# A change to a kernel

A Trainium2 kernel in raw Bass. Each change is traced through the code before it is run; then its result is given, and at the end why.

## The inputs

From the reference program:

~~~python
D_MODEL = 2048
BATCH = 1
SEQ = 256
DEPTH = 2
N_MIXERS = 2
EPS = 1e-6
CHUNK = 128
GMLP_WIDTH = D_MODEL
GMLP_GROUP = 128
GMLP_GROUPS = GMLP_WIDTH // GMLP_GROUP
HEAD_DIM = 128
HEADS_PER_GROUP = D_MODEL // 256
DILATION_CONFIGS = ((128, 1), (512, 4), (2048, 16))
N_DIL = len(DILATION_CONFIGS)
ATTN_WIDTH = HEADS_PER_GROUP * HEAD_DIM
QKV_WIDTH = 3 * N_DIL * ATTN_WIDTH
ROT_DIM = HEAD_DIM // 4
ROPE_THETA = 500000.0
FFN_DIM = 5632
CONV_WIDTH = 3
kernel_name = "hybrid_gmlp_dilated_attn_convffn"
_drawn_inputs = setup_inputs
def setup_inputs(seed: int = 0) -> dict:
    key = jax.random.key(seed)
    ks = jax.random.split(key, 24)
    n_a = (DEPTH + 1) // 2
    n_b = DEPTH // 2
    f32 = jnp.float32
    def dense(k, shape, fan_in):
        return jax.random.normal(k, shape, f32) * (fan_in ** -0.5)
    def gain(k, shape):
        return 1.0 + 0.02 * jax.random.normal(k, shape, f32)
    return {
        "x": jax.random.normal(ks[0], (BATCH, SEQ, D_MODEL), f32),
        "a_ln": gain(ks[1], (n_a, D_MODEL)),
        "a_w_in": dense(ks[2], (n_a, D_MODEL, 2 * GMLP_WIDTH), D_MODEL),
        "a_sgu_ln_g": gain(ks[3], (n_a, GMLP_WIDTH)),
        "a_sgu_ln_b": 0.02 * jax.random.normal(ks[4], (n_a, GMLP_WIDTH), f32),
        "a_w_s": dense(ks[5], (n_a, GMLP_GROUPS, CHUNK, CHUNK), CHUNK),
        "a_b_s": gain(ks[6], (n_a, GMLP_GROUPS, CHUNK)),
        "a_w_out": dense(ks[7], (n_a, GMLP_WIDTH, D_MODEL), GMLP_WIDTH),
        "b_ln": gain(ks[8], (n_b, D_MODEL)),
        "b_w_qkv": dense(ks[9], (n_b, D_MODEL, QKV_WIDTH), D_MODEL),
        "b_w_o": dense(ks[10], (n_b, ATTN_WIDTH, D_MODEL), ATTN_WIDTH),
        "ffn_ln": gain(ks[11], (DEPTH, D_MODEL)),
        "ffn_w_gate": dense(ks[12], (DEPTH, D_MODEL, FFN_DIM), D_MODEL),
        "ffn_w_up": dense(ks[13], (DEPTH, D_MODEL, FFN_DIM), D_MODEL),
        "ffn_conv_w": dense(ks[14], (DEPTH, CONV_WIDTH, FFN_DIM), CONV_WIDTH),
        "ffn_conv_b": 0.02 * jax.random.normal(ks[15], (DEPTH, FFN_DIM), f32),
        "ffn_w_down": dense(ks[16], (DEPTH, FFN_DIM, D_MODEL), FFN_DIM),
        "final_ln": gain(ks[17], (D_MODEL,)),
    }
def setup_inputs(seed=0):
    import zlib
    import numpy as np
    out = dict(_drawn_inputs(seed))
    spreads = {}
    factors = {'a_ln': 3.035,
     'a_sgu_ln_g': 7.091,
     'a_sgu_ln_b': 6.998,
     'a_b_s': 4.583,
     'b_ln': 8.0,
     'ffn_ln': 3.277,
     'ffn_conv_b': 4.669,
     'final_ln': 2.82}
    for name, (base, spread) in spreads.items():
        noise = np.random.default_rng([zlib.crc32(name.encode()), seed]).standard_normal(out[name].shape)
        drawn = base * np.exp(spread * noise) if base else spread * noise
        out[name] = __import__('jax').numpy.asarray(drawn.astype(out[name].dtype))
    for name, factor in factors.items():
        out[name] = (out[name] * factor).astype(out[name].dtype)
    return out
~~~

## The kernel

This version passes the check below. Parts that the changes do not touch are left out, as marked.

~~~python
from contextlib import ExitStack
import numpy as np
import concourse.bass as bass
from concourse import mybir
F32 = mybir.dt.float32
F32R = mybir.dt.float32r
BF16 = mybir.dt.bfloat16
ACT = mybir.ActivationFunctionType
ALU = mybir.AluOpType
AX_X = mybir.AxisListType.X
P = 128
S = 256
D = 2048
KT = D // P
FFN = 5632
FB = FFN // P
HEADS = 8
# ... lines 18 to 26 left out
UT = 8
RING = 4
AHEAD = 2
UC = UT * P
# ... lines 31 to 37 left out
V_BLOCKS = HEADS * GROUPS // V_TILES
# ... lines 39 to 41 left out
U_VLAST = U_HEADS + HEADS * HEAD_UNITS
U_WO = U_VLAST + V_UNITS
U_F1 = U_WO + KT * HEADS // UT
# ... lines 45 to 50 left out
P_QKV = P_D0 + KT // 2
HEAD_PAIRS = GROUPS
P_WO = P_QKV + HEADS * HEAD_PAIRS
# ... lines 54 to 59 stand in the diff
BLOCK_UNITS = KT * 4 // UT
SKEW = 32
LINE = 256
LAST_UNITS = FB * 4 // UT
ENDING = RING
# ... lines 65 to 75 left out
NORM_PAIRS = KT // 2
def pair_of(j):
    return bass.ds(2 * j, 2)
def one(c):
    return bass.ds(c, 1)
def gx_step(j):
    return 19 + 2 * j if j < NORM_PAIRS - 1 else 33
def wait_pos(eng, semaphore, value):
    if not isinstance(value, int) or value > 0:
        eng.wait_ge(semaphore, value)
# ... lines 86 to 91 left out
def trunk(nc, w_stream, x_t, gain_d, vecs_d, ln_row, ws_t, bs_row, mask_d, rope_d, fin_row, out):
    with ExitStack() as ctx:
        def sb(name, shape, dt=F32):
            return ctx.enter_context(nc.sbuf_tensor(name, shape, dt))
        def sem(name):
            return ctx.enter_context(nc.semaphore(name))
        row = 2 * S * 4
        sb("lead", [P, (-(-(-nc.sbuf_base // 64) * 64) % row) // 4])
        raw = [sb(f"raw{i}", [P, UC]) for i in range(RING)]
        w_hi = [sb(f"w_hi{i}", [P, UC + LINE // 4], F32R) for i in range(RING)]
        w_lo = [sb(f"w_lo{i}", [P, UC + LINE // 4], F32R) for i in range(RING)]
# ... lines 103 to 107 left out
        X = nc.alloc_sbuf_tensor_at("X", [P, KT, 2 * S], F32R, offset=x_at)
        assert x_at % row == SKEW and arena_at % row == SKEW
        vecs = sb("vecs", [P, VECS])
        gain = sb("gain", [P, KT])
        tok_std = sb("tok_std", [P, 2])
        tok_rinv = sb("tok_rinv", [P, 2])
        v_rows = sb("v_rows", [P, 2, BLOCKS])
# ... lines 115 to 133 left out
        y_rows = sb("y_rows", [P, 2, BLOCKS])
# ... lines 135 to 142 left out
        BLK = S * 4
        V = place("V", 0, [P, 2, D])
# ... lines 145 to 147 left out
        WS = place("WS", at, [P, KT, P])
        BS = place("BS", at + 8 * BLK, [P, KT, P])
# ... lines 150 to 154 left out
        OX = place("OX", 0, [P, HEADS, 2 * S], F32R)
        at = HEADS * 2 * BLK
        QK = [place(f"QK{i}", at + i * 6 * BLK, [P, GROUPS, 2, S]) for i in range(2)]
        at += 12 * BLK
        VA = place("VA", at, [P, 2, HEADS * GROUPS * E])
        at += 2 * HEADS * GROUPS * E * 4
# ... lines 161 to 171 left out
        y_junk = nc.alloc_sbuf_tensor_at("y_junk", [P, 2, COLS], F32, offset=x_at + 2 * D * 4)
        fin_gain = nc.alloc_sbuf_tensor_at("fin_gain", [P, D], F32, offset=x_at + 3 * D * 4)
        acc = [ctx.enter_context(nc.psum_tensor(f"acc{i}", [P, 2, 2 * S], F32)) for i in range(2)]
# ... lines 175 to 186 stand in the diff
        vecs_landed = sem("vecs_landed")
        ln_landed = sem("ln_landed")
        x_landed = [sem(f"x_landed{i}") for i in range(X_LOADS)]
# ... lines 190 to 194 left out
        hi_ready = sem("hi_ready")
        lo_ready = sem("lo_ready")
# ... lines 197 to 225 left out
        v_normed = sem("v_normed")
        mixed = sem("mixed")
        mix_ready = sem("mix_ready")
# ... lines 229 to 274 left out
        def placed(tiles, slot, u, a=0, b=UC):
            at = SKEW // 4 if u < U_U or U_QKV <= u < U_HEADS or U_VLAST <= u < U_WO else 0
            return tiles[slot][:, at + a:at + b]
        def by_chunk(ap):
            return ap.rearrange("p g (n t) -> p g n t", n=2)
        def mixed_of(g):
            return V[:, :, P * g:P * (g + 1)]
        def mixed_pair(j):
            return V[:, :, 2 * P * j:2 * P * (j + 1)].rearrange("p n (g t) -> p g n t", g=2)
        def over(ap, n):
            return ap[:, None, :].broadcast_to([P, n, S])
        block = ctx.enter_context(nc.Block())
        @block.sync
        def _(sp):
            def load(u, q, slot):
# ... lines 290 to 299 stand in the diff
                load_x(i)
            sp.dma_start(vecs[:, :], vecs_d).then_inc(vecs_landed, 16)
            with sp.Fori(1, UNITS // RING) as q:
                for slot in range(RING):
                    sp.wait_ge(lo_ready, RING * q + (slot + 1 - RING))
                    load(RING * q + slot, q, slot)
            def store(t, c):
                sp.dma_start(out[P * t:P * (t + 1), COLS * c:COLS * (c + 1)], Z[:, t, COLS * c:COLS * (c + 1)])\
                    .then_inc(out_written, 16)
            for t in range(2):
                sp.wait_ge(y_out_act[t], 1)
                store(t, 1)
                sp.wait_ge(y_out_dve[t], 1)
                store(t, 3)
                sp.wait_ge(y_out_act[t], 2)
                store(t, 2)
                sp.wait_ge(y_out_dve[t], 2)
                store(t, 0)
# ... lines 318 to 323 stand in the diff
            nc.gpsimd.memset(ident[:, :], 0.0).then_inc(cleared, 1)
            pool.wait_ge(cleared, 4)
            nc.gpsimd.affine_select(out=ident[:, :], in_=ident[:, :], compare_op=ALU.not_equal, fill=1.0,
                                    base=0, pattern=[[-1, P]], channel_multiplier=1).then_inc(ident_set, 1)
            def norm_sums(n, pairs):
# ... lines 329 to 331 left out
                with pool.Fori(0, pairs) as i:
                    pool.wait_ge(squared, pairs * (n - 1) + 1 + i)
                    pool.wait_ge(ss_added, pairs * n + i)
                    nc.gpsimd.tensor_tensor(ssum[:, :], ssum[:, :], sq[:, :, :].rearrange("p a b -> p (a b)"),
                                            ALU.add).then_inc(ss_added, 1)
# ... lines 337 to 339 left out
            pool.dma_start(WS[:, :, :], ws_t).then_inc(ws_landed, 16)
            pool.wait_ge(units_done, U_V + BLOCK_UNITS + 6)
            pool.dma_start(BS[:, :, :].rearrange("p a b -> p (a b)"), bs_row.partition_broadcast(P))\
# ... lines 343 to 347 left out
            pool.wait_ge(ws_landed, 16)
            nc.gpsimd.affine_select(out=WS[:, :, :], in_=WS[:, :, :], compare_op=ALU.is_ge, fill=0.0,
# ... lines 350 to 356 stand in the diff
            norm_sums(2, KT // 2)
            pool.wait_ge(units_done, U_QKV)
# ... lines 359 to 365 left out
        def _(act):
            def split_step(first, s, rounds=0):
                c = first + s + AHEAD
                slot, q = c % RING, rounds + c // RING
                act.wait_ge(raw_landed[slot], 16 * q + 16)
                wait_pos(act, units_done, RING * rounds + (c + 1 - RING))
                nc.scalar.activation(placed(w_hi, slot, c), raw[slot][:, :], ACT.Copy).then_inc(hi_ready, 1)
            def settled():
                act.wait_ge(vecs_landed, 16)
            def high_copy(pair, s, done):
                act.wait_ge(units_done, done)
                nc.scalar.activation(hc[:, :, :], acc[s][:, :, 0:S], ACT.Copy).then_inc(hcopied, 1)
            def square_pair(n, pr):
                nc.scalar.activation(sq[:, :, :], h[:, pair_of(pr), :], ACT.Square).then_inc(squared, 1)
            def norm_pair(n, pr):
                wait_pos(act, ss_added, NORM_PAIRS * n + pr)
                settled()
                for b in range(2):
# ... lines 384 to 386 left out
                    nc.scalar.activation(to, source, ACT.Copy,
                                         scale=vecs[:, one(GAINS[n] + 2 * pr + b)]).then_inc(x_hi, 1)
                square_pair(n, pr)
            def rms(n):
                act.wait_ge(ms_ready, n + 1)
                act.wait_ge(cleared, 4)
                nc.scalar.activation(std[:, :], misc[:, 0:S], ACT.Sqrt, bias=eps[:, :]).then_inc(rms_ready, 1)
            def v_evac(c, t):
                act.wait_ge(units_done, U_V + BLOCK_UNITS * (c + 1))
                act.wait_ge(tok_rinv_ready, 1)
                nc.scalar.activation(V[:, t, COLS * c:COLS * (c + 1)], acc[c % 2][:, t, :], ACT.Gelu_apprx_tanh,
                                     scale=tok_rinv[:, t:t + 1], accum_out=v_rows[:, t, c:c + 1]).then_inc(v_gelued, 1)
            def v_square(n):
                t, half = n // 2, n % 2
                act.wait_ge(v_shift_ready, 1)
                wait_pos(act, v_squared, n)
                nc.scalar.activation(v_junk[:, :], V[:, t, D // 2 * half:D // 2 * (half + 1)], ACT.Square,
                                     bias=v_shift[:, t:t + 1], accum_out=v_squares[:, t, half:half + 1])\
                    .then_inc(v_squared, 1)
            def gelu_evac(pair, pr, stage, s, dst, done):
                if stage == 0:
                    high_copy(pair, s, done)
                if stage == 1:
                    act.wait_ge(pair_taken, pair + 1)
                    settled()
                    nc.scalar.activation(dst[:, pair_of(pr), :], gu[:, :, 2:S + 2], ACT.Gelu_apprx_tanh)\
# ... lines 413 to 416 left out
            def h_turn(n):
                act.wait_ge(h_to_turn, n + 1)
                act.wait_ge(x_ready, 4 * KT)
                act.wait_ge(squared, 3 * NORM_PAIRS)
# ... lines 421 to 428 left out
            def y_out(t):
                act.wait_ge(y_biased, 1)
                act.wait_ge(y_squared, 2 * BLOCKS - 1 + t)
# ... lines 432 to 434 left out
                for c in (1, 2):
                    at = Z[:, t, COLS * c:COLS * (c + 1)]
                    nc.scalar.activation(at, at, ACT.Copy, scale=fin_rinv[:, t:t + 1]).then_inc(y_out_act[t], 1)
            def ffn_evac(layer, pair, j, stage, s, done):
# ... lines 439 to 452 left out
                if stage == 3:
                    act.wait_ge(hid_made, f + 1)
                    settled()
                    nc.scalar.activation(hid[layer][:, j, 0:S], hidden[:, :], ACT.Copy).then_inc(hid_hi, 1)
            def ffn(layer, u0, p0, ud, pd):
                if layer == 0:
                    rms(1)
                else:
# ... lines 461 to 468 left out
                    for s in range(4, 12):
# ... lines 470 to 472 left out
                        for n in (0, 1) if s == 4 else (s - 3,):
                            if n < NORM_PAIRS:
# ... lines 475 to 489 left out
            def last_down():
                for s in range(4, BLOCKS * LAST_UNITS):
# ... lines 492 to 494 left out
                        y_square(s // LAST_UNITS - 1, s % LAST_UNITS)
                nc.scalar.activation(tsum[:, 0, 0:1], eps[:, :], ACT.Sqrt).then_inc(rms_ready, 1)
# ... lines 497 to 516 stand in the diff
            for s in range(X_LOADS - AHEAD, BLOCKS * BLOCK_UNITS + 4):
                split_step(U_V, s)
                for i in SQUARED_AT.get(s, ()):
                    wait_pos(act, ss_added, i - 1)
                    nc.scalar.activation((tsum, hc)[i % 2][:, :, :], h[:, pair_of(i), :], ACT.Square)\
                        .then_inc(x_squared, 1)
                if s == BLOCK_UNITS + 5:
                    rms(0)
                    nc.scalar.activation(tok_std[:, :], misc[:, S:S + 2], ACT.Sqrt, bias=eps[:, :]).then_inc(tok_rms, 1)
# ... lines 526 to 528 left out
                for c in range(1, BLOCKS):
                    if s in (BLOCK_UNITS * (c + 1), BLOCK_UNITS * (c + 1) + 1):
                        v_evac(c, s - BLOCK_UNITS * (c + 1))
                if s == BLOCKS * BLOCK_UNITS + 3:
                    v_square(0)
            for k in range(4, KT * KT // UT + 4):
# ... lines 535 to 544 left out
                for jg in range(NORM_PAIRS):
                    if k == gx_step(jg):
                        act.wait_ge(gated, jg + 1)
                        act.wait_ge(v_normed, 2 * BLOCKS)
                        nc.scalar.activation(GX[:, pair_of(jg), 0:S], U[:, pair_of(jg), :], ACT.Copy).then_inc(gx_hi, 1)
# ... lines 550 to 560 left out
            def va_evac(b, done):
                act.wait_ge(units_done, done)
                act.wait_ge(tok_rinv_ready, 2)
                nc.scalar.activation(VA[:, 0, COLS * b:COLS * (b + 1)], acc[b % 2][:, 0, :], ACT.Copy,
                                     scale=tok_rinv[:, 0:1]).then_inc(va_ready[0], 1)
            def evac(h_, m, stage):
                pair, par = P_QKV + HEAD_PAIRS * h_ + m, h_ % 2
                if stage == 0:
                    act.wait_ge(units_done, U_HEADS + HEAD_UNITS * h_ + 4 * (m + 1))
                    act.wait_ge(pair_summed, pair)
                    nc.scalar.activation(hc[:, :, :], acc[(pair - P_QKV + 1) % 2][:, :, 0:S], ACT.Copy).then_inc(hcopied, 1)
                if stage == 1:
# ... lines 573 to 576 left out
                    nc.scalar.activation(swap[0:HALF, :, :], QK[par][2 * HALF:3 * HALF, m, :, :], ACT.Copy)\
                        .then_inc(swapped, 1)
                    nc.scalar.activation(swap[2 * HALF:3 * HALF, :, :], QK[par][0:HALF, m, :, :], ACT.Copy)\
                        .then_inc(swapped, 1)
            def softmax_exp(h_):
                for t, (a, b, _) in enumerate(score_parts):
# ... lines 583 to 585 left out
            def p_turn(h_):
                act.wait_ge(p_turned, h_ + 1)
                for a, b, c in score_parts:
                    nc.scalar.activation(pt[h_ % 2][:, a:b], sc_flat[:, c:c + b - a], ACT.Copy).then_inc(pt_ready, 1)
            def head_out(h_):
                act.wait_ge(attended, h_ + 1)
                settled()
                nc.scalar.activation(by_parity(OX[:, h_, 0:S]), parities(out_ps[h_ % 2]), ACT.Copy).then_inc(o_hi, 1)
            def head_step(h_, t):
                last = h_ - 1
# ... lines 596 to 602 stand in the diff
                    if t == (8 if h_ < HEADS else 7):
                        p_turn(last)
                if h_ < HEADS and t >= 4 and t % 4 < 2:
                    evac(h_, t // 4 - 1, t % 4)
            for s in range(4, (V_BLOCKS - 1) * V_UNITS):
                split_step(U_QKV, s)
                if s == 6:
                    rms(2)
                    nc.scalar.activation(tok_std[:, :], misc[:, S:S + 2], ACT.Sqrt, bias=eps[:, :]).then_inc(tok_rms, 1)
                if s >= V_UNITS and s % V_UNITS == 0:
                    va_evac(s // V_UNITS - 1, U_QKV + s)
            for h_ in range(HEADS):
# ... lines 615 to 619 left out
            for t in range(V_UNITS):
                split_step(U_VLAST, t)
                head_step(HEADS, t)
            last = HEADS - 1
            va_evac(V_BLOCKS - 1, U_WO)
            split_step(U_WO, 0)
            head_out(last - 1)
            split_step(U_WO, 1)
            head_out(last)
# ... lines 629 to 639 left out
        def _(dve):
            def split_step(first, s, rounds=0):
                c = first + s + AHEAD
                slot = c % RING
                dve.wait_ge(hi_ready, RING * rounds + c + 1)
                nc.vector.tensor_tensor(placed(w_lo, slot, c), raw[slot][:, :], placed(w_hi, slot, c), ALU.subtract)\
                    .then_inc(lo_ready, 1)
            def sum_pair(pair, s, added):
                dve.wait_ge(hcopied, pair + 1 - added)
                nc.vector.tensor_tensor(tsum[:, :, :], hc[:, :, :], acc[s][:, :, S:2 * S], ALU.add)\
# ... lines 650 to 657 left out
            def x_low(n, pr):
                for b in range(2):
                    dve.wait_ge(x_hi, KT * n + 2 * pr + b + 1)
                    to, source, high = X[:, 2 * pr + b, S:2 * S], h[:, 2 * pr + b, :], X[:, 2 * pr + b, 0:S]
                    if n == 2:
                        to, source, high = parities(to), by_parity(source), parities(high)
                    nc.vector.scalar_tensor_tensor(to, source, vecs[:, one(GAINS[n] + 2 * pr + b)], high,
                                                   ALU.mult, ALU.subtract).then_inc(x_ready, 1)
# ... lines 666 to 672 left out
            def add_to_h(blocks_, source, done, summed, halves):
                dve.wait_ge(units_done, done)
                to = tsum[:, 0:source.shape[1], :]
                nc.vector.tensor_tensor(to, h[:, blocks_, :], source[:, :, 0:S], ALU.add).then_inc(half_added, 1)
                dve.wait_ge(half_added, halves + 1)
                nc.vector.tensor_tensor(h[:, blocks_, :], to, source[:, :, S:2 * S], ALU.add).then_inc(pair_summed, 1)
            def residual(n, pair, pr, s, done):
                add_to_h(pair_of(pr), acc[s][:, :, :], done, pair, NORM_PAIRS * (n - 1) + pr)
            def ffn_evac(layer, pair, j, stage, s):
# ... lines 682 to 685 left out
                if stage == 1:
                    dve.wait_ge(tap2, f + 1)
                    nc.vector.scalar_tensor_tensor(conv[:, :], gu[:, 0, 1:S + 1], vecs[:, one(cv + FB + j)], conv[:, :],
                                                   ALU.mult, ALU.add).then_inc(tap1, 1)
                    dve.wait_ge(tap1, f + 1)
                    nc.vector.scalar_tensor_tensor(conv[:, :], gu[:, 0, 0:S], vecs[:, one(cv + j)], conv[:, :],
                                                   ALU.mult, ALU.add).then_inc(tap0, 1)
# ... lines 693 to 726 left out
            def y_add(c, t):
                if c < BLOCKS - 1 or t:
# ... lines 729 to 731 left out
                dve.wait_ge(h_turned, NORM_PAIRS)
                nc.vector.tensor_tensor(turned_h(t, c), by_tile(acc[c % 2][:, t, :]), turned_h(t, c), ALU.add)\
# ... lines 734 to 739 left out
            def y_out(t):
# ... lines 741 to 743 left out
                c = BLOCKS - 1
# ... lines 745 to 749 left out
            def last_down():
                for s in range(4, BLOCKS * LAST_UNITS):
# ... lines 752 to 759 left out
                    if s == BLOCKS * LAST_UNITS - 3:
                        dve.wait_ge(y_squared, 2 * (BLOCKS - 1))
                        nc.vector.reduce_sum(y_part[:, :], y_rows[:, :, 0:BLOCKS - 1], AX_X).then_inc(y_parted, 1)
                        dve.wait_ge(y_parted, 1)
                        nc.vector.tensor_scalar(y_bias[:, :], y_part[:, :], 1.0 / D, EPS, ALU.mult, ALU.add)\
                            .then_inc(y_biased, 1)
                for t in range(2):
                    y_add(BLOCKS - 1, t)
# ... lines 768 to 770 left out
            nc.vector.memset(warm_b[:, :], 0.0).then_inc(warm_set, 1)
            dve.wait_ge(gain_landed, 16)
            def first_low(kt):
# ... lines 774 to 788 stand in the diff
            for s in range(X_LOADS - AHEAD, BLOCKS * BLOCK_UNITS + 4):
                split_step(U_V, s)
                for i in SQUARED_AT.get(s, ()):
# ... lines 792 to 795 left out
                    nc.vector.tensor_tensor(ssum[:, :], ssum[:, :], source[:, :, :].rearrange("p a b -> p (a b)"),
                                            ALU.add).then_inc(ss_added, 1)
# ... lines 798 to 801 left out
                if s == BLOCKS * BLOCK_UNITS + 2:
                    dve.wait_ge(v_gelued, 2 * BLOCKS)
# ... lines 804 to 806 left out
            def v_norm(c, t):
                at = V[:, t, COLS * c:COLS * (c + 1)]
                dve.wait_ge(ln_landed, 32)
                nc.vector.scalar_tensor_tensor(at, at, v_shift[:, t:t + 1], ln_gain[:, COLS * c:COLS * (c + 1)],
                                               ALU.add, ALU.mult).then_inc(v_gained, 1)
# ... lines 812 to 823 stand in the diff
                                        GX[:, pair_of(jg), 0:S], ALU.subtract).then_inc(gx_ready, 1)
            for k in range(4, KT * KT // UT + 4):
                j = k // 4 - 1
                if k == 32:
# ... lines 828 to 834 stand in the diff
                split_step(U_U, k)
                if k % 4 == 0 and k < 32:
# ... lines 837 to 840 left out
                if k == 8:
                    dve.wait_ge(v_std_ready, 1)
                    nc.vector.reciprocal(v_rinv[:, :], v_std[:, :]).then_inc(v_rinv_ready, 1)
# ... lines 844 to 852 stand in the diff
            for s in range(4, 12):
                split_step(U_AO, s)
# ... lines 855 to 869 left out
            def evac(h_, m, stage):
                pair, par = P_QKV + HEAD_PAIRS * h_ + m, h_ % 2
                if stage == 0:
                    dve.wait_ge(hcopied, pair + 1 - ADDED_QKV)
                    nc.vector.tensor_tensor(tsum[:, :, :], hc[:, :, :], acc[(pair - P_QKV + 1) % 2][:, :, S:2 * S], ALU.add)\
# ... lines 875 to 878 left out
                if stage == 1:
# ... lines 880 to 883 left out
                    nc.vector.tensor_tensor(swap[0:rows, :, :], swap[0:rows, :, :],
                                            rope[0:rows, 1, None, :].broadcast_to([rows, 2, S]), ALU.mult)\
                        .then_inc(rope_sin, 1)
                    nc.vector.tensor_tensor(QK[par][0:rows, m, :, :], QK[par][0:rows, m, :, :],
                                            rope[0:rows, 0, None, :].broadcast_to([rows, 2, S]), ALU.mult)\
# ... lines 889 to 891 left out
                    nc.vector.tensor_tensor(QK[par][0:rows, m, :, :], QK[par][0:rows, m, :, :], swap[0:rows, :, :],
                                            ALU.add).then_inc(roped, 1)
            def mask_scores(h_):
                dve.wait_ge(mask_landed, 16)
                dve.wait_ge(scored, h_ + 1)
                for a, b, c in score_parts:
                    nc.vector.scalar_tensor_tensor(sm[:, a:b], sc_flat[:, c:c + b - a], float(E) ** -0.5, mask[:, a:b],
                                                   ALU.mult, ALU.add).then_inc(masked, 1)
                for t, (a, b, _) in enumerate(score_parts):
                    dve.wait_ge(masked, 2 * h_ + t + 1)
                    nc.vector.reduce_max(nmax[:, t:t + 1], sm[:, a:b], AX_X, negate=True).then_inc(maxed, 1)
            def normalize(h_):
# ... lines 904 to 906 left out
                for t, (a, b, _) in enumerate(score_parts):
                    nc.vector.tensor_scalar(sm[:, a:b], sm[:, a:b], rrec[:, t:t + 1], None, ALU.mult)\
                        .then_inc(normed, 1)
            def head_out(h_):
                dve.wait_ge(o_hi, h_ + 1)
                nc.vector.tensor_tensor(by_parity(OX[:, h_, S:2 * S]), parities(out_ps[h_ % 2]), by_parity(OX[:, h_, 0:S]),
                                        ALU.subtract).then_inc(o_ready, 1)
            def head_step(h_, t):
                last = h_ - 1
# ... lines 916 to 922 stand in the diff
                    if t == 5:
                        normalize(last)
                if h_ < HEADS and t >= 4 and t % 4 < 2:
# ... lines 926 to 935 left out
            for h_ in range(HEADS):
# ... lines 937 to 941 left out
            for t in range(V_UNITS):
                split_step(U_VLAST, t)
                head_step(HEADS, t)
            last = HEADS - 1
            va_evac(V_BLOCKS - 1, U_WO)
            split_step(U_WO, 0)
            head_out(last - 1)
            split_step(U_WO, 1)
            head_out(last)
# ... lines 951 to 963 left out
        def _(pe):
            def multiply(u, slot, tiles, needs=None):
                pe.wait_ge(lo_ready, u + 1)
                for n, (bank, moving, kt, first, last) in enumerate(tiles):
                    if needs:
                        needs(kt)
                    hi = w_hi[slot][:, n * P:(n + 1) * P]
                    lo = w_lo[slot][:, n * P:(n + 1) * P]
                    nc.tensor.matmul(bank, hi, moving[:, kt, :], start=first, stop=False)
                    op = nc.tensor.matmul(bank[:, S:2 * S], lo, moving[:, kt, 0:S], start=False, stop=last)
# ... lines 974 to 978 left out
            def token_unit(u, slot, pair_set, moving, k0, k_tiles, needs=None, half=None):
                if half is None:
# ... lines 981 to 987 stand in the diff
                    hi, lo = (placed(w, slot, u, COLS * j, COLS * (j + 1)) for w in (w_hi, w_lo))
                    for t in range(2):
# ... lines 990 to 995 left out
            def two_pairs(u, pair, moving, k_tiles, needs=None, after=None):
                per = 2 * k_tiles // UT
                for n in range(2 * per):
                    if n % per == 0:
                        wait_pos(pe, pair_summed, pair + n // per - 1)
                    multiply(u + n, n % RING, tiles_of(n // per, moving, k_tiles, n % per),
# ... lines 1002 to 1004 left out
            def mean_square(n):
                pe.wait_ge(ss_added, NORM_PAIRS * (n + 1))
                for b in range(2):
                    op = nc.tensor.matmul(misc[:, 0:S], mean_w[:, :], ssum[:, b * S:(b + 1) * S],
                                          start=(b == 0), stop=(b == 1))
                op.then_inc(ms_ready, 1)
            def token_mean_square(n, part):
                pe.wait_ge(ss_added, NORM_PAIRS * (n + 1))
                for t in range(2):
                    for b in range(2):
                        nc.tensor.matmul(misc[:, S + t:S + t + 1], part(b, t), mean_w[:, 0:1], start=(b == 0), stop=(b == 1))
            def normed_ready(n):
                return lambda kt: pe.wait_ge(x_ready, KT * n + kt + 1)
            def pairs_by_depth(u, pair, moving, needs, n=None, ms_at=5):
                for k in range(FIRST):
# ... lines 1020 to 1022 left out
                    multiply(u + k, k % RING, [(acc[p][:, b, :], moving, kt, kt == 0, kt == KT - 1)
# ... lines 1024 to 1027 left out
            def product(u0, p0, pairs, moving, k_tiles, needs, n=None, ms_at=3, deep=False, turn=None):
# ... lines 1029 to 1033 left out
                per = 4 * k_tiles // UT
                if turn:
                    two_pairs(u0 + per, p0 + 2, moving, k_tiles, None, turn)
# ... lines 1037 to 1042 stand in the diff
                                             h[:, 2 * n + k // 2, P * (k % 2):P * (k % 2 + 1)], ident[:, :])
                op.then_inc(h_to_turn, 1)
            def last_down():
                pe.wait_ge(hid_ready, FB * 2)
                for c in range(BLOCKS):
# ... lines 1048 to 1052 left out
                    for n in range(LAST_UNITS - (ENDING if c == BLOCKS - 1 else 0)):
# ... lines 1054 to 1056 left out
                        token_unit(u0 + n, (u0 + n) % RING, c % 2, hid[1], 2 * n, FB, needs)
                c = BLOCKS - 1
                for t in range(2):
                    for n in range(LAST_UNITS - ENDING, LAST_UNITS):
                        u = U_D1 + LAST_UNITS * c + n
                        slot = u % RING
                        pe.wait_ge(lo_ready, u + 1)
                        for j in range(2):
                            kt = 2 * n + j
                            hi, lo = w_hi[slot][:, COLS * j:COLS * (j + 1)], w_lo[slot][:, COLS * j:COLS * (j + 1)]
# ... lines 1067 to 1075 left out
            def down(layer, ud, pd):
                with pe.Fori(0, 2) as i:
                    pe.wait_ge(hid_ready, FB * (layer + 1))
                    for c in range(4):
                        wait_pos(pe, pair_summed, pd + 4 * i + c - 1)
                        for n in range(11):
# ... lines 1082 to 1084 left out
                            multiply(ud + 44 * i + 11 * c + n, (11 * c + n) % RING, tiles_of(c % 2, hid[0], FB, n), needs)
            pe.wait_ge(warm_set, 2)
            for n, (tile, cols) in enumerate(((warm_r, 512),) * 10):
                nc.tensor.matmul(acc[1][:, 1, 0:cols], tile[:, 0:P], tile[:, 0:cols], start=True, stop=True)
            pe.wait_ge(cleared, 4)
            pe.wait_ge(ident_set, 1)
            for u in range(BLOCKS * BLOCK_UNITS):
                c = u // BLOCK_UNITS
# ... lines 1093 to 1099 stand in the diff
            for k in range(KT * KT // UT):
                if k % 4 == 0:
                    if k < 8:
# ... lines 1103 to 1117 stand in the diff
            product(U_AO, P_AO, KT // 2, GX, KT, gx_needed, deep=True)
            product(U_F0, P_F0, FB, X, KT, normed_ready(1), 1)
            down(0, U_D0, P_D0)
# ... lines 1121 to 1136 left out
            def attend(h_):
                pe.wait_ge(pt_ready, 2 * h_ + 2)
                for t in range(2):
                    pe.wait_ge(va_ready[t], (GROUPS * h_ + GROUPS - 1) // V_TILES + 1)
                def v(g, t):
                    return VA[:, t, E * (GROUPS * h_ + g):E * (GROUPS * h_ + g + 1)]
                both = pt[h_ % 2][:, :].rearrange("p (t c) -> p t c", t=2)
                for n in range(2):
                    nc.tensor.matmul(out_ps[h_ % 2], v(0, n), both[:, :, P * n:P * (n + 1)], start=(n == 0), stop=False)
                for t in range(2):
                    for g in range(1, GROUPS):
                        op = nc.tensor.matmul(out_ps[h_ % 2][:, P * t:P * (t + 1)], v(g, t),
                                              both[:, t, S + P * (g - 1):S + P * g], start=False,
                                              stop=(t == 1 and g == GROUPS - 1))
                op.then_inc(attended, 1)
            def of_last(h_, t):
# ... lines 1153 to 1162 stand in the diff
                    token_unit(u, u % RING, b % 2, X, 2 * n, KT, needs)
                    if b == 0 and n == 5:
                        token_mean_square(2, lambda b, t: by_parity(ssum[:, S * b:S * (b + 1)])[:, t, :])
                        mean_square(2)
                    if b == V_BLOCKS - 1:
                        of_last(HEADS - 1, n)
# ... lines 1169 to 1175 left out
            for h_ in range(HEADS):
                for t in range(HEAD_UNITS):
# ... lines 1178 to 1186 left out
                    multiply(u, u % RING, [(acc[(pair + 1) % 2][:, t % 4 // 2, :], X, kt, kt == 0, kt == KT - 1)
# ... lines 1188 to 1191 left out
            last = HEADS - 1
            def out_tiles(n, kts):
                return [(acc[n // 2][:, n % 2, :], OX, kt, kt == 0, kt == HEADS - 1) for kt in kts]
            def out_part(n, kts):
                for t, (bank, moving, kt, first, last_tile) in zip(kts, out_tiles(n, kts)):
                    hi, lo = w_hi[n][:, t * P:(t + 1) * P], w_lo[n][:, t * P:(t + 1) * P]
                    nc.tensor.matmul(bank, hi, moving[:, kt, :], start=first, stop=False)
                    op = nc.tensor.matmul(bank[:, S:2 * S], lo, moving[:, kt, 0:S], start=False, stop=last_tile)
                return op
            early = range(HEADS - 2)
            pe.wait_ge(lo_ready, U_WO + 1)
            pe.wait_ge(pair_summed, P_WO)
            out_part(0, early)
            attend(last - 1)
            pe.wait_ge(lo_ready, U_WO + 2)
            out_part(1, early)
            attend(last)
            pe.wait_ge(lo_ready, U_WO + 3)
            out_part(2, early)
            pe.wait_ge(o_ready, HEADS - 1)
            for n in range(3):
                out_part(n, [HEADS - 2])
            pe.wait_ge(o_ready, HEADS)
            for n in range(3):
                out_part(n, [HEADS - 1]).then_inc(units_done, 1)
            multiply(U_WO + 3, 3, out_tiles(3, range(HEADS)))
            with pe.Fori(1, KT // 4) as i:
                two_pairs(U_WO + 4 * i, P_WO + 2 * i, OX, HEADS)
# ... lines 1220 to 1232 left out
def stream(a_w_in, a_w_out, b_w_qkv, b_w_o, gate, up, down):
    w_in = blocks(a_w_in)
    ffn = [np.stack([blocks(g), blocks(u)], 1) for g, u in zip(gate, up)]
    qkv = b_w_qkv.reshape(D, 3, GROUPS, HEADS, E).transpose(3, 2, 1, 0, 4)
    qk = qkv[:, :, 0:2][..., np.array(head_order())].reshape(HEADS, 2 * GROUPS, D, E)
    v = by_tokens(qkv[:, :, 2].reshape(HEADS * GROUPS, KT, P, E))
# ... lines 1239 to 1241 left out
    return np.ascontiguousarray(tiles.reshape(UNITS, UT, P, P).transpose(0, 2, 1, 3)).reshape(UNITS, P, UC)
# ... lines 1243 to 1262 left out
def kernel(x, a_ln, a_w_in, a_sgu_ln_g, a_sgu_ln_b, a_w_s, a_b_s, a_w_out, b_ln, b_w_qkv, b_w_o,
# ... lines 1264 to 1268 left out
    arrays = {
        "w_stream": stream(f(a_w_in)[0], f(a_w_out)[0], f(b_w_qkv)[0], f(b_w_o)[0],
                           f(ffn_w_gate), f(ffn_w_up), f(ffn_w_down)),
        "x_t": f(x)[0].T.reshape(KT, P, S).transpose(1, 0, 2),
# ... lines 1273 to 1288 left out
~~~

## The check

Each version is built for the chip and then run in the instruction-level simulator with its race detector on. The run must end, and the outputs must be finite and agree with the reference within bounds. A version can fail by a data race, a semaphore race, a deadlock, NaN or inf, wrong values, a read of memory that it has not written, or a refusal by the build. The simulator fills memory that was never written with NaN and refuses most reads of bytes that still belong to an earlier tile.

## Change 1, to the kernel above

~~~diff
--- before.py
+++ after.py
@@ -54,6 +54,7 @@
 P_F1 = P_WO + KT // 2
 P_D1 = P_F1 + FB
 X_LOADS = KT // 2
+HALVED = 2
 SQUARED_AT = {6: (0, 1), 7: (2,), 8: (3, 4), 9: (5,), 10: (6, 7)}
 COLS = 4 * P
 BLOCKS = D // COLS
@@ -175,12 +176,12 @@
         sc_ps = ctx.enter_context(nc.psum_tensor("sc_ps", [P, 3, 512], F32))
         sc_flat = sc_ps[:, :, :].rearrange("p b c -> p (b c)")
         misc = ctx.enter_context(nc.psum_tensor("misc", [P, 512], F32))
-        mix_ps = [sc_ps[:, 2, 0:S], misc[:, 0:S]]
+        mix_ps = [sc_ps[:, 0, :], sc_ps[:, 1, :], sc_ps[:, 2, :], misc[:, :]]
         out_ps = [sc_ps[:, 2, 0:S], misc[:, 0:S]]
         score_parts = ((0, Q0, 0), (Q0, SC, Q0))
         turned = [sc_ps[:, 0, :], sc_ps[:, 1, :], sc_ps[:, 2, :], misc[:, :]]
         raw_landed = [sem(f"raw_landed{i}") for i in range(RING)]
-        raw_half = sem("raw_half")
+        raw_half = [sem(f"raw_half{i}") for i in range(HALVED)]
         hi_half = sem("hi_half")
         lo_half = sem("lo_half")
         gain_landed = sem("gain_landed")
@@ -290,10 +291,10 @@
                 sp.dma_start(raw[slot][:, :], w_stream[u, :, :]).then_inc(raw_landed[slot], 16)
             def load_x(i):
                 sp.dma_start(h[:, 2 * i:2 * i + 2, :], x_t[:, 2 * i:2 * i + 2, :]).then_inc(x_landed[i], 16)
-            load_x(0)
-            sp.dma_start(raw[0][:, 0:UC // 2], w_stream[0, :, 0:UC // 2]).then_inc(raw_half, 16)
-            sp.dma_start(raw[0][:, UC // 2:UC], w_stream[0, :, UC // 2:UC]).then_inc(raw_landed[0], 16)
-            for slot in range(1, RING):
+            for u in range(HALVED):
+                sp.dma_start(raw[u][:, 0:UC // 2], w_stream[u, :, 0:UC // 2]).then_inc(raw_half[u], 16)
+                sp.dma_start(raw[u][:, UC // 2:UC], w_stream[u, :, UC // 2:UC]).then_inc(raw_landed[u], 16)
+            for slot in range(HALVED, RING):
                 load_x(slot)
                 load(slot, 0, slot)
             for i in range(RING, X_LOADS):
@@ -318,6 +319,7 @@
             sp.wait_ge(out_written, 8 * 16)
         @block.gpsimd
         def _(pool):
+            pool.dma_start(gain[:, :], gain_d).then_inc(gain_landed, 16)
             nc.gpsimd.memset(mean_w[:, :], 1.0 / D).then_inc(cleared, 1)
             nc.gpsimd.memset(eps[:, :], EPS).then_inc(cleared, 1)
             nc.gpsimd.memset(gu[:, :, 0:2], 0.0).then_inc(cleared, 1)
@@ -350,7 +352,7 @@
                                     base=0, pattern=[[0, KT], [1, P]], channel_multiplier=-1).then_inc(ws_masked, 1)
             for j in range(KT // 2 - 1):
                 pool.wait_ge(gelued, P_U + j + 1)
-                pool.wait_ge(mix_ready, 2 * j + 2)
+                pool.wait_ge(mix_ready, j + 1)
                 nc.gpsimd.tensor_tensor(by_chunk(U[:, 2 * j:2 * j + 2, :]), by_chunk(U[:, 2 * j:2 * j + 2, :]),
                                         mixed_pair(j), ALU.mult).then_inc(gated, 1)
             norm_sums(1, KT // 2)
@@ -497,20 +499,22 @@
                 for t in range(2):
                     y_square(BLOCKS - 1, t)
                     y_out(t)
-            act.dma_start(gain[:, :], gain_d).then_inc(gain_landed, 16)
+            for i in range(HALVED):
+                act.dma_start(h[:, 2 * i:2 * i + 2, :], x_t[:, 2 * i:2 * i + 2, :]).then_inc(x_landed[i], 16)
             act.wait_ge(cleared, 4)
             nc.scalar.activation(std[:, 0:1], eps[:, :], ACT.Copy).then_inc(rms_ready, 1)
             act.wait_ge(gain_landed, 16)
             def x_high(kt):
                 act.wait_ge(x_landed[kt // 2], 16)
                 nc.scalar.activation(X[:, kt, 0:S], h[:, kt, :], ACT.Copy, scale=gain[:, kt:kt + 1]).then_inc(x_hi, 1)
-            x_high(0)
-            act.wait_ge(raw_half, 16)
-            nc.scalar.activation(placed(w_hi, 0, 0, 0, UC // 2), raw[0][:, 0:UC // 2], ACT.Copy).then_inc(hi_half, 1)
-            x_high(1)
-            act.wait_ge(raw_landed[0], 16)
-            nc.scalar.activation(placed(w_hi, 0, 0, UC // 2, UC), raw[0][:, UC // 2:UC], ACT.Copy).then_inc(hi_ready, 1)
-            for i in range(1, X_LOADS):
+            for u in range(HALVED):
+                x_high(2 * u)
+                act.wait_ge(raw_half[u], 16)
+                nc.scalar.activation(placed(w_hi, u, u, 0, UC // 2), raw[u][:, 0:UC // 2], ACT.Copy).then_inc(hi_half, 1)
+                x_high(2 * u + 1)
+                act.wait_ge(raw_landed[u], 16)
+                nc.scalar.activation(placed(w_hi, u, u, UC // 2, UC), raw[u][:, UC // 2:UC], ACT.Copy).then_inc(hi_ready, 1)
+            for i in range(HALVED, X_LOADS):
                 x_high(2 * i)
                 x_high(2 * i + 1)
                 split_step(U_V, i - AHEAD)
@@ -596,7 +600,7 @@
                 if last >= 0:
                     if t in (0, 1):
                         evac(last, GROUPS - 1, t)
-                    if t == 0 and 0 < last < HEADS - 1:
+                    if t == 4 and 0 < last < HEADS - 1:
                         head_out(last - 1)
                     if t == 4:
                         softmax_exp(last)
@@ -774,15 +778,14 @@
                 dve.wait_ge(x_hi, kt + 1)
                 nc.vector.scalar_tensor_tensor(X[:, kt, S:2 * S], h[:, kt, :], gain[:, kt:kt + 1], X[:, kt, 0:S],
                                                ALU.mult, ALU.subtract).then_inc(x_ready, 1)
-            first_low(0)
-            dve.wait_ge(hi_half, 1)
-            nc.vector.tensor_tensor(placed(w_lo, 0, 0, 0, UC // 2), raw[0][:, 0:UC // 2], placed(w_hi, 0, 0, 0, UC // 2),
-                                    ALU.subtract).then_inc(lo_half, 1)
-            first_low(1)
-            dve.wait_ge(hi_ready, 1)
-            nc.vector.tensor_tensor(placed(w_lo, 0, 0, UC // 2, UC), raw[0][:, UC // 2:UC], placed(w_hi, 0, 0, UC // 2, UC),
-                                    ALU.subtract).then_inc(lo_ready, 1)
-            for i in range(1, X_LOADS):
+            for u in range(HALVED):
+                for half, (high, low) in enumerate(((hi_half, lo_half), (hi_ready, lo_ready))):
+                    first_low(2 * u + half)
+                    a, b = UC // 2 * half, UC // 2 * (half + 1)
+                    dve.wait_ge(high, u + 1)
+                    nc.vector.tensor_tensor(placed(w_lo, u, u, a, b), raw[u][:, a:b], placed(w_hi, u, u, a, b),
+                                            ALU.subtract).then_inc(low, 1)
+            for i in range(HALVED, X_LOADS):
                 first_low(2 * i)
                 first_low(2 * i + 1)
                 split_step(U_V, i - AHEAD)
@@ -812,12 +815,12 @@
                 dve.wait_ge(v_gained, 2 * c + t + 1)
                 nc.vector.scalar_tensor_tensor(at, at, v_rinv[:, t:t + 1], ln_bias[:, COLS * c:COLS * (c + 1)],
                                                ALU.mult, ALU.add).then_inc(v_normed, 1)
-            def mix_bias(g):
-                dve.wait_ge(mixed, g + 1)
-                if g == 0:
+            def mix_bias(j):
+                dve.wait_ge(mixed, j + 1)
+                if j == 0:
                     dve.wait_ge(bs_landed, 16)
-                nc.vector.tensor_tensor(mixed_of(g), mix_ps[g % 2].rearrange("p (n t) -> p n t", n=2),
-                                        BS[:, g, None, :].broadcast_to([P, 2, P]), ALU.add).then_inc(mix_ready, 1)
+                nc.vector.tensor_tensor(mixed_pair(j), mix_ps[j % 4].rearrange("p (g n t) -> p g n t", g=2, n=2),
+                                        BS[:, pair_of(j), None, :].broadcast_to([P, 2, 2, P]), ALU.add).then_inc(mix_ready, 1)
             def gx_low(jg):
                 dve.wait_ge(gx_hi, jg + 1)
                 nc.vector.tensor_tensor(GX[:, pair_of(jg), S:2 * S], U[:, pair_of(jg), :],
@@ -828,7 +831,7 @@
                     scale_pair(P_U + j, j % 2)
                 if k == 33:
                     dve.wait_ge(gelued, P_U + NORM_PAIRS)
-                    dve.wait_ge(mix_ready, KT)
+                    dve.wait_ge(mix_ready, NORM_PAIRS)
                     nc.vector.tensor_tensor(by_chunk(U[:, KT - 2:, :]), by_chunk(U[:, KT - 2:, :]),
                                             mixed_pair(NORM_PAIRS - 1), ALU.mult).then_inc(gated, 1)
                     gx_low(NORM_PAIRS - 1)
@@ -844,9 +847,8 @@
                     dve.wait_ge(v_rinv_ready, 1)
                 if 8 <= k < 8 + 2 * BLOCKS:
                     v_norm((k - 8) // 2, (k - 8) % 2)
-                g = k - 13
-                if 0 <= g < KT:
-                    mix_bias(g)
+                if k > 12 and k % 4 in (1, 2) and 2 * (k // 4 - 3) + k % 4 - 1 < NORM_PAIRS:
+                    mix_bias(2 * (k // 4 - 3) + k % 4 - 1)
                 for jg in range(NORM_PAIRS - 1):
                     if k == gx_step(jg):
                         gx_low(jg)
@@ -916,7 +918,7 @@
                 if last >= 0:
                     if t in (0, 1):
                         evac(last, GROUPS - 1, t)
-                    if t == 0 and 0 < last < HEADS - 1:
+                    if t == 4 and 0 < last < HEADS - 1:
                         head_out(last - 1)
                     if t == 3:
                         mask_scores(last)
@@ -981,7 +983,7 @@
                     pe.wait_ge(lo_ready, u + 1)
                 for j in range(2):
                     if half is not None:
-                        pe.wait_ge((lo_half, lo_ready)[j], 1)
+                        pe.wait_ge((lo_half, lo_ready)[j], u + 1)
                     kt = k0 + j
                     if needs:
                         needs(kt)
@@ -1037,6 +1039,10 @@
                 with pe.Fori(2 if turn else 1, pairs // 2) as i:
                     two_pairs(u0 + per * i, p0 + 2 * i, moving, k_tiles)
             def h_turn(n):
+                if n % 2 == 0:
+                    for m in (n, n + 1):
+                        turn_pair(m)
+            def turn_pair(n):
                 wait_pos(pe, h_turned, n - 3)
                 for k in range(4):
                     op = nc.tensor.transpose(turned[n % 4][:, P * k:P * (k + 1)],
@@ -1093,7 +1099,7 @@
                 if c > 1 and u % BLOCK_UNITS == 0:
                     pe.wait_ge(v_gelued, 2 * (c - 1))
                 token_unit(U_V + u, u % RING, c % 2, X, 2 * (u % BLOCK_UNITS), KT, normed_ready(0) if c == 0 else None,
-                           True if u == 0 else None)
+                           True if u < HALVED else None)
                 if u == BLOCK_UNITS + 4:
                     token_mean_square(0, lambda b, t: ssum[:, S * b + P * t:S * b + P * (t + 1)])
                     mean_square(0)
@@ -1103,15 +1109,18 @@
                         pe.wait_ge(v_gelued, 6 + k // 2)
                     wait_pos(pe, pair_summed, P_U + k // 4 - 1)
                 multiply(U_U + k, k % RING, tiles_of(k // 4 % 2, X, KT, k % 4))
-                g = k - 12
-                if 0 <= g < KT:
-                    pe.wait_ge(v_normed, 2 * (g // 4 + 1))
-                    wait_pos(pe, mix_ready, g - 1)
+                c = k // 4 - 3
+                if k % 4 == 0 and 0 <= c < BLOCKS:
+                    pe.wait_ge(v_normed, 2 * (c + 1))
                     pe.wait_ge(ws_masked, 1)
-                    for n in range(2):
-                        op = nc.tensor.matmul(mix_ps[g % 2][:, P * n:P * (n + 1)],
-                                              V[:, n, P * g:P * (g + 1)], WS[:, g, :], start=True, stop=True)
-                    op.then_inc(mixed, 1)
+                    for j in (2 * c, 2 * c + 1):
+                        wait_pos(pe, mix_ready, j - 3)
+                        for g in (2 * j, 2 * j + 1):
+                            for n in range(2):
+                                a = S * (g % 2) + P * n
+                                op = nc.tensor.matmul(mix_ps[j % 4][:, a:a + P], V[:, n, P * g:P * (g + 1)], WS[:, g, :],
+                                                      start=True, stop=True)
+                        op.then_inc(mixed, 1)
             def gx_needed(kt):
                 if kt % 2 == 0:
                     pe.wait_ge(gx_ready, kt // 2 + 1)
@@ -1153,10 +1162,10 @@
                 if h_ >= 0:
                     if t == 2:
                         scores(h_)
+                        if 0 < h_ < HEADS - 1:
+                            attend(h_ - 1)
                     if t == 6:
                         p_turn(h_)
-                    if t == 9 and h_ < HEADS - 2:
-                        attend(h_)
             def v_block(b, u0, needs=None):
                 for n in range(V_UNITS):
                     u = u0 + n
~~~

### Trace

1. Hunks in order.
   - `HALVED = 2` is new.
   - `mix_ps` grows from two half banks to four banks: `sc_ps` 0, 1, 2 and `misc`. `raw_half` becomes a list.
   - SP halves the loads of units 0 and 1 and drops x loads 0 and 1.
   - The Pool queue takes the `gain` DMA.
   - The Pool gating count becomes `j + 1`.
   - ACT issues x loads 0 and 1, and splits two units by halves.
   - ACT and DVE `head_out` move from t 0 to t 4.
   - DVE start-up is rewritten; `mix_bias` works per pair; the final `mix_ready` wait is `NORM_PAIRS`.
   - PE: half waits use `u + 1`, `h_turn` issues two turns on even n, half mode covers u < 2, mixing is batched per four groups, and `attend(h_ - 1)` follows `scores(h_)`.

2. Start-up loads. SP covers x loads 2, 3, then 4 to 7; ACT covers 0 and 1. All eight `x_landed` semaphores get one 16. `raw_landed[1]` gets its first 16 from the second half of unit 1, and `raw_half[1]` is its own semaphore, so no two DMAs share a count. `gain_landed` has one producer, the Pool DMA, and both readers wait for 16. Nothing is lost here.

3. Start-up splits. For u = 0 ACT does x 0, half (`hi_half` 1), x 1, half (`hi_ready` 1); for u = 1, x 2, `hi_half` 2, x 3, `hi_ready` 2. The loop then starts at i = 2 with `split_step(U_V, 0)`, c = 2, so unit 1 is neither skipped nor doubled. DVE waits `high >= u + 1`, in the same order, and `first_low(2 * u + half)` matches the x order. PE on unit 1 waits `lo_half` 2 for columns 0:512 and `lo_ready` 2 for 512:1024, with kt 2 and 3. Could `lo_half` 2 be met early? Only DVE increments it, once per unit, in order. The addresses go through `placed` on both sides with the same u. Closed.

4. Mixing, shapes. Pair j writes columns `S * (g % 2) + P * n` of one bank: 0, 128, 256, 384, exactly 512 fp32. The DVE view `(g n t)` reads that order. `mixed_pair(j)` is V columns 256j to 256j+255 as p g n t; the bias view is [P,2,2,P] with n broadcast. Each operand has three free dimensions, and only one input is in PSUM, as the Trainium skill's page on PSUM requires of VectorE. Does `start=True` four times in a bank harm earlier columns? The same page says that flag clears the bits over the bank but not the data, and each product is one complete matmul, so the earlier columns stand.

5. Mixing, order. PE acts at k = 12, 16, 20, 24 with c = 0..3 and j = 2c, 2c+1. DVE runs `mix_bias` at k = 13, 14, 17, 18, 21, 22, 25, 26, giving j = 0..7; k = 29 gives 8 and is excluded. Reuse: j = 4 takes bank 0 and waits `mix_ready` 1, meaning pair 0 is drained; j = 7 waits 4, pair 3 drained. A bank is therefore never written while DVE reads it. `v_normed` 2(c+1) covers V columns 512c to 512c+511, which are groups 4c to 4c+3. V is overwritten in place only after `mixed >= j + 1`, which follows the last read of that pair.

6. Mixing, progress. DVE at k = 13 waits `mixed` 1, posted by PE after unit 12, whose low half DVE made at k = 10. PE at k = 20 waits `mix_ready` 1 and 2, from DVE k = 13 and 14. ACT at k = 19 needs `gated` 1, which needs `mix_ready` 1. For jg = 6 at k = 31, `mix_ready` 7 comes at DVE k = 25. No cycle. The Pool count j + 1 and the last wait, 8, match one increment per pair.

7. `misc` as a mixing bank. It holds the mean squares of norm 0 first. ACT reads both before the later `v_evac` calls, and PE reaches mixing only behind `v_gelued` and `v_normed`, so j = 3 cannot overwrite an unread sum. Norm 1 writes `misc` after the residual of the GX product, which needs `gx_ready`, hence `gated` or the final DVE product, hence all `mix_ready`. Closed on both sides.

8. Attention move. PE now runs attend 0..5 at `of_last(1..6, 2)`, and the tail still runs 6 and 7. ACT and DVE `head_out(last - 1)` at t 4, last = 1..6, gives 0..5. So each head is done once. Is `out_ps[h % 2]` rewritten before `head_out(h - 2)` has read it? `attend(h)` waits `pt_ready` 2h+2. ACT `p_turn(h)` at t 8 follows ACT `head_out(h - 1)` at t 4; DVE `normalize(h)` at t 5 follows DVE `head_out(h - 1)` at t 4, and the turned probabilities come from it. Both readers are ahead, even by one head more than needed.

9. `pt` and deadlock. `pt[h % 2]` is rewritten by `p_turn(h + 2)` in step h+3; ACT has already waited `attended` h+1 in step h+2. At step 2, ACT t 4 waits `attended` 1, which PE posts at t 2 after `scores(1)`; PE needs `pt_ready` 2 from step 1 and V block 1. The evacuations feeding `scores(1)` stand at t 0 and 1, before the wait. `scores` lands in 1024 columns, going by `both` (two halves of 512), so bank 2 is free of scores. DVE `mask_scores` reads other banks than `attend` writes.

10. Final turns. `turn_pair(n)` waits `h_turned` n - 3, the right value for four banks, now with n+1 issued at the place of n. Does this close a cycle? At n = 6, turn 7 needs `h_turned` 4, so ACT `h_turn(3)`. The call lines are left out. If ACT's visible n = s - 3 list drives those calls with the usual split of two ahead, that step asks only for units before the blocked place, so no cycle appears. h is final: PE has passed the `normed_ready` waits for the preceding product.

11. Turn 3 writes `misc` one unit earlier. Could ACT `rms` of norm 3 still be reading? Its place and that of the mean square are left out. PE at that unit waits for a `lo_ready` that ACT feeds in order; elsewhere `rms` follows its sum by one step, well before. The printed lines show no fault, but this order is not fully visible.

12. Forecast. The riskiest new access is `attend` rewriting `out_ps`; the `pt_ready` wait with `head_out` before `normalize` and `p_turn` closes it. The residue is the unseen turn schedule and any unseen wait on the old `mix_ready` count. Every printed count balances, so a pass is expected.

Verdict before the run: it passes the check (chance of passing: 83 in 100).

### Result

The version passed the check. It also gave the right result on a Trainium2 chip.

## Why change 1 passed

A near version deadlocked:

~~~text
DeadlockException: Deadlock detected!
simulate(): machine quiescent with 17 timeline(s) still parked — deadlock:
  core 0 I-11794: parked on SemWait { wait: SyncWait { sync_type: semaphore, id: 125, ant_name: Some("lo_ready"), wait_mode: sem_ge_reg, wait_value: None, wait_reg: Some("SP_tmp_99") }, receive_overhead_ns: 0 }
  core 0 I-1974: parked on SemWait { wait: SyncWait { sync_type: semaphore, id: 183, ant_name: Some("attended"), wait_mode: sem_ge_imm, wait_value: Some(7), wait_reg: None }, receive_overhead_ns: 4 }
[cut]
~~~

From that version to this one:

~~~diff
--- before.py
+++ after.py
@@ -601,5 +601,5 @@
                     if t in (0, 1):
                         evac(last, GROUPS - 1, t)
-                    if t == 4 and last:
+                    if t == 4 and 0 < last < HEADS - 1:
                         head_out(last - 1)
                     if t == 4:
@@ -919,5 +919,5 @@
                     if t in (0, 1):
                         evac(last, GROUPS - 1, t)
-                    if t == 4 and last:
+                    if t == 4 and 0 < last < HEADS - 1:
                         head_out(last - 1)
                     if t == 3:
@@ -1163,5 +1163,5 @@
                     if t == 2:
                         scores(h_)
-                        if h_:
+                        if 0 < h_ < HEADS - 1:
                             attend(h_ - 1)
                     if t == 6:
@@ -1212,4 +1212,5 @@
             pe.wait_ge(pair_summed, P_WO)
             out_part(0, early)
+            attend(last - 1)
             pe.wait_ge(lo_ready, U_WO + 2)
             out_part(1, early)
~~~

The risk is moving `attend` later while `head_out` moves to t 4. `attend(h_)` waits for `va_ready[t]` of `(GROUPS * h_ + GROUPS - 1) // V_TILES + 1`. With three groups, and four tiles per block (`COLS` over a head width of 128), head 5 needs 5 and head 6 needs 6. The sixth V block is evacuated by `va_evac(V_BLOCKS - 1, U_WO)`, which waits until the whole last V block is multiplied and stands after ACT's and DVE's `head_step(HEADS, t)` loops.

So head 6 cannot be attended inside that block. `if 0 < h_ < HEADS - 1:` stops the early calls at `attend(5)`, `0 < last < HEADS - 1` stops the early `head_out` at 5, and `attend(last - 1)` in the tail serves head 6, after PE has issued the block.

The near version used `if h_:` and `t == 4 and last`. PE would then wait for `va_ready` 6 in the last block, while `head_out(6)` waits for `attended` 7 ahead of `va_evac`: a cycle. The message shows a wait on `attended` 7, and one on `lo_ready` through an SP register, likely the weight loader. PE's own wait is likely in the cut part. The rule comes from the code; the message agrees.

The trace in hindsight. Steps 8 and 9 carry the attention part, and reach a pass without the decisive count. Step 8 rightly finds heads 0 to 5 early and 6 and 7 in the tail, but no step asks why head 6 must wait: step 9 checks V block 1 for head 0 only, and `va_ready` 6 is never formed.

Step 8 is false in "even by one head more than needed" for head 7: the guard skips `head_out(6)` at t 4, so `p_turn(7)`, which stands at t 7 and not t 8, and `normalize(7)` follow only `head_out(5)`, exactly the one needed.

Step 10 rested on left-out call lines, step 11 on the unseen place of norm 3's sum, and step 9 on a score width inferred from `both`. The passing run shows no deadlock or race there, and the chip result was right.

To carry over. When an attention product is moved to another step of a software pipeline, compute for the last heads which V block its wait demands, and check that this block's evacuation does not stand behind the product or a reader of its result.
